# A change to a kernel

A Trainium2 kernel in raw Bass. Each change is traced through the code before it is run; then its result is given, and at the end why.

## The inputs

From the reference program:

~~~python
D_MODEL = 1024
BATCH = 1
SEQ = 256
DEPTH = 2
CHUNK = 64
N_MIXERS = 2
HG_HEADS = 8
HG_KEY = 128
HG_VAL = D_MODEL // HG_HEADS
HG_KEY_TOT = HG_HEADS * HG_KEY
SW_Q_HEADS = 16
SW_KV_HEADS = 4
SW_HEAD_DIM = D_MODEL // SW_Q_HEADS
SW_GROUP = SW_Q_HEADS // SW_KV_HEADS
WINDOW = 128
WINDOW_CHUNKS = WINDOW // CHUNK
ROPE_THETA = 500000.0
ROPE_DIM = SW_HEAD_DIM // 4
D_FF = 2816
FFN_RES_WEIGHT = 0.5
NORM_EPS = 1e-6
N_ADA = 9
N_HGRN = (DEPTH + 1) // 2
N_SWA = DEPTH // 2
kernel_name = "hybrid_hgrn2_swa_sink_macaron_adaln"
_drawn_inputs = setup_inputs
def setup_inputs(seed: int = 0) -> dict:
    key = jax.random.key(seed)
    ks = jax.random.split(key, 24)
    D = D_MODEL
    def w(k, shape, fan_in):
        return jax.random.normal(k, shape, jnp.float32) * fan_in ** -0.5
    def small(k, shape, s=0.02):
        return jax.random.normal(k, shape, jnp.float32) * s
    offsets = jax.random.randint(ks[2], (BATCH, 1), 0, 64) * CHUNK
    positions = (offsets + jnp.arange(SEQ, dtype=jnp.int32)[None, :]).astype(jnp.int32)
    return {
        "x": jax.random.normal(ks[0], (BATCH, SEQ, D), jnp.float32),
        "c": jax.random.normal(ks[1], (BATCH, D), jnp.float32),
        "positions": positions,
        "ada_w": w(ks[3], (DEPTH, D, N_ADA * D), D),
        "ada_b": small(ks[4], (DEPTH, N_ADA * D)),
        "norm_g": 1.0 + small(ks[5], (DEPTH, 3, D)),
        "ffn1_w_gu": w(ks[6], (DEPTH, D, 2 * D_FF), D),
        "ffn1_w_down": w(ks[7], (DEPTH, D_FF, D), D_FF),
        "ffn2_w_gu": w(ks[8], (DEPTH, D, 2 * D_FF), D),
        "ffn2_w_down": w(ks[9], (DEPTH, D_FF, D), D_FF),
        "hg_w_in": w(ks[10], (N_HGRN, D, 2 * HG_KEY_TOT + 2 * D), D),
        "hg_lower_bounds": small(ks[11], (DEPTH + 1, HG_KEY_TOT), 0.1),
        "hg_norm_g": 1.0 + small(ks[12], (N_HGRN, D)),
        "hg_w_out": w(ks[13], (N_HGRN, D, D), D),
        "sw_w_qkv": w(ks[14], (N_SWA, D, (SW_Q_HEADS + 2 * SW_KV_HEADS) * SW_HEAD_DIM), D),
        "sw_b_qkv": small(ks[15], (N_SWA, (SW_Q_HEADS + 2 * SW_KV_HEADS) * SW_HEAD_DIM)),
        "sw_sinks": jax.random.normal(ks[16], (N_SWA, SW_Q_HEADS), jnp.float32),
        "sw_w_out": w(ks[17], (N_SWA, SW_Q_HEADS * SW_HEAD_DIM, D), SW_Q_HEADS * SW_HEAD_DIM),
        "sw_b_out": small(ks[18], (N_SWA, D)),
        "final_norm_g": 1.0 + small(ks[19], (D,)),
    }
def setup_inputs(seed=0):
    import zlib
    import numpy as np
    out = dict(_drawn_inputs(seed))
    spreads = {}
    factors = {'norm_g': 3.182,
     'hg_lower_bounds': 8.0,
     'hg_norm_g': 8.0,
     'sw_b_qkv': 5.114,
     'sw_sinks': 64.0,
     'sw_b_out': 28.519,
     'final_norm_g': 8.316}
    for name, (base, spread) in spreads.items():
        noise = np.random.default_rng([zlib.crc32(name.encode()), seed]).standard_normal(out[name].shape)
        drawn = base * np.exp(spread * noise) if base else spread * noise
        out[name] = __import__('jax').numpy.asarray(drawn.astype(out[name].dtype))
    for name, factor in factors.items():
        out[name] = (out[name] * factor).astype(out[name].dtype)
    return out
~~~

## The kernel

This version passes the check below. Parts that the changes do not touch are left out, as marked.

~~~python
from contextlib import ExitStack
import numpy as np
import concourse.bass as bass
from concourse import mybir
ALU = mybir.AluOpType
ACT = mybir.ActivationFunctionType
AX = mybir.AxisListType.X
F32 = mybir.dt.float32
F32R = mybir.dt.float32r
I32 = mybir.dt.int32
U8 = mybir.dt.uint8
P = 128
D = 1024
T = 256
KT = D // P
TG = T // P
# ... lines 17 to 24 left out
CH = 64
NP_HG = 4
# ... lines 27 to 42 left out
ADA_SWA = 65
# ... lines 44 to 91 left out
def trunk(nc, x, c, positions, ada_w, ada_b, norm_g, ffn1_w_gu, ffn1_w_down, ffn2_w_gu, ffn2_w_down,
# ... lines 93 to 96 left out
    with ExitStack() as ctx:
        def sb(name, shape, dt=F32):
            return ctx.enter_context(nc.sbuf_tensor(name, shape, dt))
        def sem(name):
            return ctx.enter_context(nc.semaphore(name))
# ... lines 102 to 105 left out
        xT = sb("xT", [P, KT, T])
        h_hi = sb("h_hi", [P, KT, T], F32R)
        h_lo = sb("h_lo", [P, KT, T], F32R)
        mix = sb("mix", [P, KT, T])
# ... lines 110 to 132 left out
        gcol = sb("gcol", [P, KT])
# ... lines 134 to 136 left out
        sink = sb("sink", [P, KT])
        sink_all = sb("sink_all", [P, 2 * KT])
# ... lines 139 to 143 left out
        at_0 = sb("at_0", [P, 4, T])
        stat = sb("stat", [P, 2, 8, 4])
        psum = [ctx.enter_context(nc.psum_tensor(f"bank{i}", [P, 512], F32)) for i in range(8)]
# ... lines 147 to 154 stand in the diff
        w_lo_ready = sem("w_lo_ready")
        w_used = sem("w_used")
        ada_step = sem("ada_step")
# ... lines 158 to 173 left out
        x_ready = sem("x_ready")
# ... lines 175 to 185 left out
        proj_read = sem("proj_read")
        gates_used = sem("gates_used")
# ... lines 188 to 193 left out
        osd_ready = sem("osd_ready")
        o_normed = sem("o_normed")
        mix_hi = sem("mix_hi")
# ... lines 197 to 202 stand in the diff
        s_max = sem("s_max")
        p_exp = sem("p_exp")
        p_norm = sem("p_norm")
        pt_mm = sem("pt_mm")
        pt_copied = sem("pt_copied")
        o_mm = sem("o_mm")
# ... lines 209 to 230 left out
        def y_wait(eng, b, m):
            m |= 1
            if b in (2, 5):
                eng.wait_ge(w_used, 2 * (UNIT_BASE["hgrn"] + 16 if b == 2 else UNIT_BASE["swa"] + 6) + m + 1)
# ... lines 235 to 251 left out
        def _(sp):
            def load_unit(u, src, i=0, k=KT, free_at=None):
                slot, turn = even(u, i)
# ... lines 255 to 313 left out
            def ffn_stream(n):
                first = 3 if n == 1 else 2
# ... lines 316 to 351 left out
            sp.dma_start(out[0].rearrange("(g p) d -> p g d", p=P),
                         mix[:, :, :].rearrange("p (g a) t -> p g (a t)", g=TG)).then_inc(stored, 16)
# ... lines 354 to 361 left out
        rq_t, rk_t = m512[0:4], m512[4:6]
        vt_t, vmix_t = m512[6], m512[7]
# ... lines 364 to 369 stand in the diff
            return raw_cols(slot)[:, :, half * P:(half + 1) * P]
        def ring_half(ring, slot, kind):
            v = ring[:, slot, :]
            return v if kind == "D" else v.rearrange("p (k c) -> p k c", k=KT)
        def split_hi(act, job, unit, half, kind, i=0):
            slot, turn = even(unit, i)
            act.wait_ge(raw_landed[slot], 16 * (turn + 1))
            if job >= JOBS:
                act.wait_ge(w_used, job + 12 * i - JOBS + 1)
            nc.scalar.activation(ring_half(w_hi, job % JOBS, kind), raw_half(slot, half, kind), ACT.Copy)\
                .then_inc(w_hi_ready, 1)
        def split_lo(dve, job, unit, half, kind, i=0):
            slot = unit % RAW
            dve.wait_ge(w_hi_ready, job + 12 * i + 1)
            ins = nc.vector.tensor_tensor(ring_half(w_lo, job % JOBS, kind), raw_half(slot, half, kind),
                                          ring_half(w_hi, job % JOBS, kind).bitcast(F32), ALU.subtract)
            ins.then_inc(w_lo_ready, 1)
# ... lines 387 to 402 left out
        def unit_jobs(u):
            return [(2 * u, u, 0, "C"), (2 * u + 1, u, 1, "C")]
# ... lines 405 to 430 left out
        def ada_before(n, it, hf_):
            if (it, hf_) == (0, 0):
                return None, 0
# ... lines 434 to 440 stand in the diff
        def r_bank(r):
            return 4 + RING_AT[("R", r)] % 2
        def p_block(b):
            return p_t[b % 2][:, :, :].rearrange("p a (b t) -> p (a b) t", b=2)
        def pt_block(b):
            return pt_t[b % 2][:, :, :].rearrange("p a (b t) -> p (a b) t", b=2)
# ... lines 447 to 453 left out
        def _(act):
            link = [0]
            def linked(ins):
                link[0] += 1
                ins.then_inc(act_link, 1)
                act.wait_ge(act_link, link[0])
# ... lines 460 to 466 left out
            def ada_rows():
                for a in range(ADA_PE):
                    act.wait_ge(ada_pe, a + 1)
                    nc.scalar.activation(ada_row[:, a, :], psum[a][0:1, 0:T], ACT.Copy).then_inc(ada_row_read, 1)
            def stage_part(b):
# ... lines 472 to 474 left out
                for m in range(KT):
                    act.wait_ge(x_ready, 8 * b + m + 1)
                    if b or m >= 4:
                        act.wait_ge(ss_done, 8 * b + m - 3)
                    nc.scalar.activation(sq[:, m % 4, :], xT[:, m, :], ACT.Square).then_inc(sq_ready, 1)
# ... lines 480 to 506 left out
            def out_evac(m):
                act.wait_ge(out_t, 2 * m + 2)
                dst = mix[:, :, :].rearrange("p (g a) t -> p g (a t)", g=TG)[:, :, m * P:(m + 1) * P]
                nc.scalar.activation(dst, psum[m % 4][:, 0:T].rearrange("p (g t) -> p g t", g=TG), ACT.Copy)\
                    .then_inc(out_copied, 2)
            def ffn_half(n, it, hf_, i=0):
# ... lines 513 to 520 left out
                nc.scalar.activation(a_hi[:, hf_, :], act_f[:, hf_, :], ACT.Copy).then_inc(a_hi_ready, 1)
# ... lines 522 to 531 left out
            def hgrn():
                u = UNIT_BASE["hgrn"]
                evac = [0]
                act.wait_ge(lb_ready, 1)
                def proj_evac(w):
                    bank = psum[w % 4][:, :].rearrange("p (a t) -> p a t", a=2)
                    act.wait_ge(w_used, 2 * (u + w + 1))
                    if w < 12 and w % 3 == 2:
# ... lines 540 to 542 left out
                        nc.scalar.activation(v_t[p % 2][:, :, :], bank, ACT.Copy).then_inc(proj_read, 1)
                        return
                    if evac[0]:
                        act.wait_ge(gates_used, evac[0])
                    if w >= 12 or w % 3 == 0:
                        evac[0] += 1
                        if w:
                            act.wait_ge(fk_ready, min(w // 3, NP_HG))
# ... lines 551 to 555 left out
                    ins.then_inc(proj_read, 1)
                    if w < 12 and w % 3 == 1:
                        p = w // 3
                        act.wait_ge(proj_read, w + 1)
                        if p >= 2:
                            act.wait_ge(chain_mm, STEP_AT[(p - 2, 7)] + 1)
                        for hh in range(2):
                            j = 2 * p + hh
                            nc.scalar.activation(f_t[p % 2][:, hh, :], sg_t[0][:, hh, :], ACT.Identity,
                                                 scale=oml[:, j:j + 1], bias=lb[:, j:j + 1])
# ... lines 566 to 575 stand in the diff
                        if ws != w:
                            continue
                        if s == "O":
# ... lines 579 to 581 left out
                            nc.scalar.activation(o_t[:, :, :], chain_bank(c_), ACT.Copy)
                            nc.scalar.activation(osd_t[:, :, :], chain_bank(c_), ACT.Square)\
                                .then_inc(osq_ready, 1)
                        if s == "S":
# ... lines 586 to 596 stand in the diff
            def swa():
                u = UNIT_BASE["swa"]
                def evac(w):
                    if w == 1:
# ... lines 601 to 607 stand in the diff
                    for t in range(2):
                        nc.scalar.activation(raw_t[i % 2][:, t, :], bank[:, t * T:(t + 1) * T], ACT.Identity,
                                             bias=vec[:, col + t:col + t + 1]).then_inc(sw_evac, 1)
                def softmax(b):
                    n = b % 4
                    keys = CH if n == 0 else 2 * CH
                    act.wait_ge(s_max, b + 1)
                    if b >= 2:
                        act.wait_ge(pt_mm, b - 1)
                    for j in range(4):
                        nc.scalar.activation(p_block(b)[:, j, 0:keys], psum[s_bank(b)][:, j * P:j * P + keys],
                                             ACT.Exp, scale=0.125, bias=stat[:, b % 2, 2, j:j + 1],
                                             accum_out=stat[:, b % 2, 4, j:j + 1]).then_inc(p_exp, 1)
                    nc.scalar.activation(stat[:, b % 2, 5, :], stat[:, b % 2, 3, :], ACT.Exp).then_inc(p_exp, 1)
                def pt_copy(b):
                    keys = CH if b % 4 == 0 else 2 * CH
                    act.wait_ge(pt_mm, b + 1)
                    if b >= 2:
                        act.wait_ge(o_mm, b - 1)
# ... lines 627 to 651 stand in the diff
            ffn(0)
            stage_part(1)
# ... lines 654 to 664 left out
        def _(pe):
            def product(dst, hi, lo, rhi, rlo, first, last, group=False):
                nc.tensor.matmul(dst, hi, rhi, start=first, stop=False, skip_group_check=group)
                nc.tensor.matmul(dst, hi, rlo, start=False, stop=False, skip_group_check=group)
                return nc.tensor.matmul(dst, lo, rhi, start=False, stop=last, skip_group_check=group)
            def w_tiles(job, k):
                s = job % JOBS
                return w_hi[:, s, k * P:(k + 1) * P], w_lo[:, s, k * P:(k + 1) * P]
# ... lines 673 to 685 left out
            def ada_reduce(a, step=0, i=0):
                pe.wait_ge(ada_step, 8 * made(a) + 8 * step * i + 8)
                if made(a):
                    pe.wait_ge(ada_out, made(a) + step * i)
                col = 2 * (a % 2)
                for t in range(2):
                    ins = nc.tensor.matmul(psum[ADA_BANK][:, col + t:col + t + 1],
                                           acc[:, a % 2, t * P:(t + 1) * P], ones[:, 0:1], start=True, stop=True)
                ins.then_inc(ada_sum, 1)
# ... lines 695 to 722 left out
            def gate_up(n, it, hf_, i=0):
# ... lines 724 to 730 left out
                for k in range(KT):
                    if it == 0 and hf_ == 0:
                        pe.wait_ge(h_lo_ready, h_count(b) + k + 1)
                    for t in range(2):
                        hi, lo = w_tiles(jg + t, k)
                        ins = product(psum[4 + hf_][:, t * T:(t + 1) * T], hi, lo, h_hi[:, k, :], h_lo[:, k, :],
                                      k == 0 and t == 0, k == KT - 1, group=True)
                ins.then_inc(w_used, 2)
            def down(n, it, hf_, i=0, first=False, last=False):
# ... lines 740 to 742 left out
                pe.wait_ge(w_lo_ready, job + 12 * i + 1)
                pe.wait_ge(a_lo_ready, g + 4 * i + 1)
                for m in range(KT):
                    hi, lo = w_tiles(job, m)
                    ins = product(y_acc(m), hi, lo, a_hi[:, hf_, :], a_lo[:, hf_, :], first and m % 2 == 0, last,
                                  group=True)
                    if last:
                        ins.then_inc(y_done, 1)
                if last:
                    pe.wait_ge(y_done, 8 * Y_STAGES.index((1, 3, 4, 6)[n]) + 8)
                    pe.sem_inc(w_used, 1)
                else:
                    ins.then_inc(w_used, 1)
# ... lines 756 to 765 left out
            def ffn(n):
# ... lines 767 to 771 left out
                iteration(n, NIT - 1)
                down(n, NIT - 1, 1, last=True)
# ... lines 774 to 781 stand in the diff
                            pe.wait_ge(h_lo_ready, h_count(b) + k + 1)
# ... lines 783 to 791 stand in the diff
                for g in range(TG):
                    tok = slice(g * P, (g + 1) * P)
                    for k in range(KT):
                        wh = w_hi[:, s:s + 2, k * P:(k + 1) * P]
                        wl = w_lo[:, s:s + 2, k * P:(k + 1) * P]
# ... lines 797 to 817 stand in the diff
                    if c_ >= 3:
                        _, pp, prev = STEPS[c_ - 3]
                        if prev == "O":
                            pe.wait_ge(osq_ready, pp + 1)
                        elif prev == "S":
                            pe.wait_ge(osd_ready, pp + 1)
                        else:
                            pe.wait_ge(chain_read_dve, sum(x_[2] not in ("O", "S") for x_ in STEPS[:c_ - 2]))
                    bank = chain_bank(c_)
                    q, k = q_t[p % 2], k_t[p % 2]
                    if s == "D":
                        pe.wait_ge(gates_used, p + 1)
# ... lines 830 to 835 left out
                    elif s == "O":
                        pe.wait_ge(chain_read_dve, 9 * (p + 1))
                        pe.wait_ge(proj_read, 3 * p + 3)
# ... lines 839 to 848 left out
                    else:
# ... lines 850 to 852 left out
                        for hh in range(2):
# ... lines 854 to 857 left out
                            for g in range(TG):
                                ins = nc.tensor.matmul(bank[:, 0, (hh * TG + g) * 64:(hh * TG + g + 1) * 64],
                                                       kl[:, hh, g * P:(g + 1) * P], ql[:, hh, g * 64:(g + 1) * 64],
# ... lines 861 to 866 stand in the diff
                        if w < 12 and w % 3 == 2:
                            proj_tokens(u + w, psum[w % 4])
                        else:
                            proj(u + w, psum[w % 4], 1, w == 0)
                    for c_, (ws, p, s) in enumerate(STEPS):
                        if ws == w:
# ... lines 873 to 879 stand in the diff
                    if i < 2:
                        return
                    kind, j = RING45[i - 2]
                    if kind in "CR":
                        pe.wait_ge(rope_done, j + 1)
                    else:
                        pe.wait_ge(p_exp, 5 * (j + 1))
                def rotate(r):
                    pe.wait_ge(sw_evac, 2 * max(r, 1))
                    for what in ("C", "R") if r < 2 else ("R",):
                        ring_wait(RING_AT[(what, r)])
                        bank = psum[4 + RING_AT[(what, r)] % 2]
# ... lines 892 to 900 left out
                    ins.then_inc(rope_mm, 1)
                def scores(b):
# ... lines 903 to 920 stand in the diff
                    pe.wait_ge(p_norm, b + 1)
                    if b >= 2:
                        pe.wait_ge(pt_copied, b - 1)
                    elif b == 0:
                        pe.wait_ge(ada_out, made(ADA_LAST))
                    for jj in range(4):
                        ins = nc.tensor.transpose(psum[6 + b % 2][0:keys, jj * P:(jj + 1) * P],
                                                  p_block(b)[:, jj, 0:keys], con[:, K_ID:K_ID + P])
                    ins.then_inc(pt_mm, 1)
                def outputs(b):
                    jh, n = b // 4, b % 4
# ... lines 932 to 977 stand in the diff
            mean_squares(2)
            ffn(1)
# ... lines 980 to 995 left out
        def _(dve):
            link = [0]
            def linked(ins):
                link[0] += 1
                ins.then_inc(dve_link, 1)
                dve.wait_ge(dve_link, link[0])
# ... lines 1002 to 1007 left out
            for t, (dst, n) in enumerate(((adab[:, 0:72], 72), (adab[:, 72:144], 72), (vec[:, :], C_ROWS))):
                dve.wait_ge(stage_t, 3)
                nc.vector.tensor_copy(dst, psum[4][:, t * P:t * P + n]).then_inc(vec_ready, 1)
# ... lines 1011 to 1014 left out
            for r in range(3):
                nc.vector.tensor_tensor(small[:, r, :], lbr[:, r, :], small[:, 3, :], ALU.subtract)\
                    .then_inc(const_set, 1)
            dve.wait_ge(const_set, 6)
# ... lines 1019 to 1026 stand in the diff
            linked(nc.vector.tensor_scalar(xr[:, 1, :], xr[:, 1, :], MAGIC, None, ALU.subtract))
            parts = (6.28125, 0.0019340515136718750, float(2 * np.pi - 6.28125 - 0.0019340515136718750))
            for part in parts:
                linked(nc.vector.scalar_tensor_tensor(out=xr[:, 0, :], in0=xr[:, 1, :], scalar=-part,
# ... lines 1031 to 1034 left out
            nc.vector.tensor_scalar(xr[:, 0, :], xr[:, 0, :], float(np.pi / 2), None, ALU.add).then_inc(angle, 1)
            def ada_steps(a, step=0, i=0):
                place, landed = ada_place(a)
                w = place.rearrange("p (k c) -> p k c", k=KT)
                def one(k):
                    if k == 0:
                        dve.wait_ge(landed, 16 * ada_turn(a) + 8 * step * i)
                        nc.vector.tensor_scalar(acc[:, a % 2, :], w[:, 0, :], c_act[:, 0:1], None, ALU.mult)\
                            .then_inc(ada_step, 1)
                        return
                    dve.wait_ge(ada_step, 8 * made(a) + 8 * step * i + k)
                    nc.vector.scalar_tensor_tensor(out=acc[:, a % 2, :], in0=w[:, k, :], scalar=c_act[:, k:k + 1],
                                                   in1=acc[:, a % 2, :], op0=ALU.mult, op1=ALU.add).then_inc(ada_step, 1)
                return one
            def ada_finish(a, step=0, i=0):
                dve.wait_ge(ada_sum, made(a) + step * i + 1)
                col = 2 * (a % 2)
                at = bass.ds(2 * a + 2 * step * i, 2)
                nc.vector.tensor_tensor(adac[:, at], psum[ADA_BANK][:, col:col + 2], adab[:, at], ALU.add)\
                    .then_inc(ada_out, 1)
            dve.wait_ge(c_ready, 1)
            for a in range(ADA_PE, ADA_START):
                if a == ADA_PE:
                    for m in range(KT):
                        dve.wait_ge(y_done, (m | 1) + 1)
                        nc.vector.tensor_copy(xT[:, m, :], y_acc(m)).then_inc(x_ready, 1)
                one = ada_steps(a)
# ... lines 1062 to 1072 left out
            def stage_part(b):
# ... lines 1074 to 1088 left out
                    nc.vector.tensor_copy(scol[:, :], vec[:, C_FINAL:C_FINAL + KT]).then_inc(cols_ready, 1)
                dve.wait_ge(cols_ready, b + 1)
                if b == 5:
# ... lines 1092 to 1102 stand in the diff
                dve.wait_ge(x_ready, 8 * b + 8)
                if b == 0:
                    for j in stage_jobs(b, KT - 1):
                        split_lo(dve, *j)
# ... lines 1107 to 1113 left out
                for m in range(KT + 1):
# ... lines 1115 to 1121 left out
                    if m and b < 6:
                        dve.wait_ge(hf_ready, g)
                        sh = shift_col(b) + m - 1
                        nc.vector.scalar_tensor_tensor(out=h_lo[:, m - 1, :], in0=xr[:, (m - 1) % 4, :],
                                                       scalar=adac[:, sh:sh + 1],
                                                       in1=h_hi[:, m - 1, :].bitcast(F32), op0=ALU.add,
                                                       op1=ALU.subtract).then_inc(h_lo_ready, 1)
                for j in stage_jobs(b, "end"):
                    split_lo(dve, *j)
            def ffn_half(n, it, hf_, i=0):
                jobs = ffn_splits(n, it, hf_)
                a, step = ada_of(n, it, hf_)
                one = ada_steps(a, step, i) if a is not None else None
# ... lines 1135 to 1171 left out
            def hgrn():
# ... lines 1173 to 1214 left out
                def take(c_, p, s):
# ... lines 1216 to 1218 left out
                    bank = chain_bank(c_)
# ... lines 1220 to 1229 left out
                    else:
                        h = 1 << s
                        n = 64 // h
                        dst = at[:, :, 0, :].rearrange("p q (n b h) -> p q n b h", b=2, h=h)[:, :, :, 1, :]
# ... lines 1234 to 1241 left out
                def normed(p):
                    dve.wait_ge(osd_ready, p + 1)
                    linked(nc.vector.reciprocal(osd_t[:, :, :], osd_t[:, :, :]))
                    for hh in range(2):
                        j = 2 * p + hh
                        ins = nc.vector.scalar_tensor_tensor(out=mix[:, j, :], in0=o_t[:, hh, :],
                                                             scalar=vec[:, C_HGN + j:C_HGN + j + 1],
                                                             in1=osd_t[:, hh, :], op0=ALU.mult, op1=ALU.mult)
                        if hh == 0:
# ... lines 1251 to 1260 stand in the diff
                        one = ada_steps(a)
                        for k in range(KT):
                            one(k)
# ... lines 1264 to 1272 left out
                    for c_, (ws, p, s) in enumerate(STEPS):
                        if ws == w and s not in ("O", "S"):
# ... lines 1275 to 1285 stand in the diff
            def swa():
                u = UNIT_BASE["swa"]
                def rope(r):
                    src = psum[4 + RING_AT[("C", r)] % 2][:, :].rearrange("p (a t) -> p a t", a=2) if r < 2 \
                        else raw_t[(r - 1) % 2]
                    dst = rk_t[r] if r < 2 else rq_t[r - 2]
                    cb = cosb[:, :].unsqueeze(1).broadcast_to([P, 2, T])
                    sb_ = sinb[:, :].unsqueeze(1).broadcast_to([P, 2, T])
                    dve.wait_ge(rope_mm, r + 1)
                    if r:
                        dve.wait_ge(rope_done, r)
# ... lines 1297 to 1304 stand in the diff
                        vt_t[:, :, :], psum[2][:, :].rearrange("p (a t) -> p a t", a=2),
                        bv[:, :].unsqueeze(1).broadcast_to([P, 2, T]), ALU.add).then_inc(sw_v, 1)
                    dve.wait_ge(sw_v, 1)
                    nc.vector.tensor_copy(vmix_t[0:64, 0, :], vt_t[0:64, 1, :])
                    nc.vector.tensor_copy(vmix_t[64:P, 0, :], vt_t[64:P, 0, :]).then_inc(sw_v, 1)
                def bound(b):
                    jh, n = b // 4, b % 4
                    keys = CH if n == 0 else 2 * CH
                    st = stat[:, b % 2, :, :]
                    dve.wait_ge(s_mm, b + 1)
                    if b >= 2:
                        dve.wait_ge(p_exp, 5 * (b - 1))
                    snk = sink[:, 4 * jh:4 * jh + 4]
                    linked(nc.vector.tensor_reduce(
                        st[:, 0, :], psum[s_bank(b)][:, :].rearrange("p (j t) -> p j t", j=4)[:, :, 0:keys], AX,
                        ALU.max))
                    linked(nc.vector.scalar_tensor_tensor(out=st[:, 1, :], in0=st[:, 0, :], scalar=0.125, in1=snk,
                                                          op0=ALU.mult, op1=ALU.max))
                    nc.vector.tensor_scalar(st[:, 2, :], st[:, 1, :], -1.0, None, ALU.mult)
                    nc.vector.tensor_tensor(st[:, 3, :], snk, st[:, 1, :], ALU.subtract).then_inc(s_max, 1)
                def norm(b):
                    keys = CH if b % 4 == 0 else 2 * CH
                    st = stat[:, b % 2, :, :]
                    dve.wait_ge(p_exp, 5 * (b + 1))
                    linked(nc.vector.tensor_tensor(st[:, 6, :], st[:, 4, :], st[:, 5, :], ALU.add))
                    linked(nc.vector.reciprocal(st[:, 7, :], st[:, 6, :]))
# ... lines 1331 to 1356 stand in the diff
                    if b == 6:
                        for jp in range(2):
# ... lines 1359 to 1367 stand in the diff
                                        h_hi[:, 2 * jp:2 * jp + 2, :].bitcast(F32), ALU.subtract).then_inc(mix_lo, 1)
            stage_part(0)
# ... lines 1370 to 1375 left out
            nc.vector.tensor_scalar(oml[:, :], lb[:, :], -1.0, 1.0, ALU.mult, ALU.add).then_inc(lb_ready, 1)
# ... lines 1377 to 1405 left out
~~~

## The check

Each version is built for the chip and then run in the instruction-level simulator with its race detector on. The run must end, and the outputs must be finite and agree with the reference within bounds. A version can fail by a data race, a semaphore race, a deadlock, NaN or inf, wrong values, a read of memory that it has not written, or a refusal by the build. The simulator fills memory that was never written with NaN and refuses most reads of bytes that still belong to an earlier tile.

## Change 1, to the kernel above

~~~diff
--- before.py
+++ after.py
@@ -147,8 +147,6 @@
         SUMS, ADA_BANK = 7, 6
         def y_acc(m):
             return psum[m // 2][:, (m % 2) * T:(m % 2 + 1) * T]
-        def y_pair(m):
-            return psum[4 + (m // 2) % 2][:, (m % 2) * T:(m % 2 + 1) * T]
         raw_landed = [sem(f"raw_landed{i}") for i in range(RAW)]
         ada_landed = [sem(f"ada_landed{i}") for i in range(2)]
         w_hi_ready = sem("w_hi_ready")
@@ -197,6 +195,7 @@
         mix_lo = sem("mix_lo")
         sw_evac = sem("sw_evac")
         sw_v = sem("sw_v")
+        k_mixed = sem("k_mixed")
         rope_mm = sem("rope_mm")
         rope_done = sem("rope_done")
         s_mm = sem("s_mm")
@@ -364,6 +363,8 @@
         raw_t = m512[8:10]
         rope_t = m512[10:12]
         p_t, pt_t = m512[12:14], m512[14:16]
+        rkmix_t = at_0
+        Q_BANK = [3, 0, 2, 3]
         def raw_half(slot, half, kind):
             if kind == "D":
                 return raw[:, slot, half * HALF:(half + 1) * HALF]
@@ -434,7 +435,8 @@
             return ada_of(n, *((it, 0) if hf_ else (it - 1, 1)))
         def chain_bank(c_):
             return psum[(4, 5, 7)[c_ % 3]][:, :].rearrange("p (a t) -> p a t", a=2)
-        RING45 = [("C", 0), ("R", 0), ("C", 1)] + [("R", i) for i in range(1, 5)] + [("S", 0), ("R", 5)] + [("S", i) for i in range(1, 8)]
+        RING45 = [("C", 0), ("R", 0), ("C", 1), ("R", 1), ("R", 2), ("R", 3), ("S", 0), ("S", 1), ("R", 4), ("S", 2),
+                  ("R", 5)] + [("S", i) for i in range(3, 8)]
         RING_AT = {k: i for i, k in enumerate(RING45)}
         def s_bank(b):
             return 4 + RING_AT[("S", b)] % 2
@@ -566,10 +568,18 @@
                             ins = nc.scalar.activation(k_t[p % 2][:, hh, :], sg_t[1][:, hh, :], ACT.Copy,
                                                        scale=oml[:, j:j + 1])
                         ins.then_inc(fk_ready, 1)
+                def mix_round(p):
+                    act.wait_ge(gates_used, NP_HG + p + 1)
+                    nc.scalar.activation(h_hi[:, 2 * p:2 * p + 2, :], mix[:, 2 * p:2 * p + 2, :], ACT.Copy)\
+                        .then_inc(mix_hi, 1)
                 for w in range(18):
                     if w < 16:
                         for j in unit_jobs(u + w + 2):
                             split_hi(act, *j)
+                    if w == 16:
+                        act.wait_ge(w_used, 2 * (u + 16))
+                        for p in range(NP_HG - 1):
+                            mix_round(p)
                     if 1 <= w <= 16:
                         proj_evac(w - 1)
                     for c_, (ws, p, s) in enumerate(STEPS):
@@ -586,11 +596,7 @@
                             act.wait_ge(chain_mm, c_ + 1)
                             nc.scalar.activation(osd_t[:, :, :], chain_bank(c_), ACT.Sqrt, scale=8.0,
                                                  bias=eps_t[:, 0:1]).then_inc(osd_ready, 1)
-                act.wait_ge(w_used, 2 * (u + 16))
-                for p in range(NP_HG):
-                    act.wait_ge(gates_used, NP_HG + p + 1)
-                    nc.scalar.activation(h_hi[:, 2 * p:2 * p + 2, :], mix[:, 2 * p:2 * p + 2, :], ACT.Copy)\
-                        .then_inc(mix_hi, 1)
+                mix_round(NP_HG - 1)
                 for w in range(18, 20):
                     for j in unit_jobs(u + w):
                         split_hi(act, *j)
@@ -601,7 +607,7 @@
                         return
                     act.wait_ge(w_used, 2 * (u + w + 1))
                     i = w - 1 if w else 0
-                    bank = psum[0 if w == 0 else (2 + i) % 4]
+                    bank = psum[0 if w == 0 else Q_BANK[i - 1]]
                     col = C_BQ + (2 * (i - 1) if w else KT)
                     if i >= 2:
                         act.wait_ge(rope_done, i)
@@ -627,25 +633,43 @@
                     nc.scalar.activation(pt_t[b % 2][0:keys, :, :],
                                          psum[6 + b % 2][0:keys, :].rearrange("p (a t) -> p a t", a=2), ACT.Copy)\
                         .then_inc(pt_copied, 1)
-                for w in range(7):
-                    if w < 6:
-                        for j in unit_jobs(u + w + 2):
-                            split_hi(act, *j)
-                    if w >= 1:
-                        evac(w - 1)
-                for b in range(10):
-                    if b < 8:
-                        softmax(b)
-                    if 1 <= b < 9:
-                        pt_copy(b - 1)
-                    if b in (5, 9):
-                        for jp in range(2):
-                            o_split(4 * (b == 9) // 2 + jp, b)
-                for w in range(8, 10):
+                def k_mix(r):
+                    act.wait_ge(rope_done, r + 1)
+                    for t, chunk in enumerate((2, 1)):
+                        ins = nc.scalar.activation(rkmix_t[:, 2 * r:2 * r + 2, t * CH:(t + 1) * CH],
+                                                   rk_t[r][:, :, chunk * CH:(chunk + 1) * CH], ACT.Copy)
+                    ins.then_inc(k_mixed, 1)
+                def split_unit(w):
                     for j in unit_jobs(u + w):
                         split_hi(act, *j)
-            def o_split(jp, b):
-                act.wait_ge(o_mm, 4 if b == 5 else 8)
+                for w in range(4):
+                    split_unit(w + 2)
+                    if w:
+                        evac(w - 1)
+                    if w == 3:
+                        k_mix(0)
+                        k_mix(1)
+                evac(3)
+                split_unit(6)
+                evac(4)
+                split_unit(7)
+                softmax(0)
+                softmax(1)
+                evac(5)
+                pt_copy(0)
+                for b in range(2, 8):
+                    softmax(b)
+                    pt_copy(b - 1)
+                    if b == 5:
+                        for jp in range(2):
+                            o_split(jp)
+                pt_copy(7)
+                for jp in range(2, 4):
+                    o_split(jp)
+                split_unit(8)
+                split_unit(9)
+            def o_split(jp):
+                act.wait_ge(o_mm, 4 * (jp // 2) + 4)
                 nc.scalar.activation(h_hi[:, 2 * jp:2 * jp + 2, :], psum[jp][:, :].rearrange("p (a t) -> p a t", a=2),
                                      ACT.Copy).then_inc(mix_hi, 1)
             stage_part(0)
@@ -774,8 +798,8 @@
                 last = ada_of(n, NIT - 1, 1)[0]
                 if last is not None:
                     ada_reduce(last)
-            def proj(unit, bank, b, first):
-                for t in range(2):
+            def proj(unit, bank, b, first, tiles=(0, 1)):
+                for t in tiles:
                     pe.wait_ge(w_lo_ready, 2 * unit + t + 1)
                     for k in range(KT):
                         if first and t == 0:
@@ -783,9 +807,7 @@
                         hi, lo = w_tiles(2 * unit + t, k)
                         ins = product(bank[:, t * T:(t + 1) * T], hi, lo, h_hi[:, k, :], h_lo[:, k, :],
                                       k == 0, k == KT - 1)
-                    if t == 0:
-                        ins.then_inc(w_used, 1)
-                ins.then_inc(w_used, 1)
+                    ins.then_inc(w_used, 1)
             def proj_tokens(unit, bank):
                 pe.wait_ge(w_lo_ready, 2 * unit + 2)
                 s = (2 * unit) % JOBS
@@ -797,21 +819,18 @@
                         ins = product(bank[:, g * T:(g + 1) * T], h_hi[:, k, tok], h_lo[:, k, tok], wh, wl,
                                       k == 0, k == KT - 1)
                 ins.then_inc(w_used, 2)
-            def out_proj(u, b):
-                r = 4 * (b == 5)
-                for mp in range(4):
-                    unit = u + mp
-                    for t in range(2):
-                        m = 2 * mp + t
-                        pe.wait_ge(w_lo_ready, 2 * unit + t + 1)
-                        if mp >= 2 and t == 0:
-                            pe.wait_ge(x_ready, 8 * b + 2 * (mp - 1))
-                        for k in range(KT):
-                            if m == 0:
-                                pe.wait_ge(mix_lo, r + k // 2 + 1)
-                            hi, lo = w_tiles(2 * unit + t, k)
-                            ins = product(y_pair(m), hi, lo, h_hi[:, k, :], h_lo[:, k, :], k == 0, k == KT - 1)
-                        ins.then_inc(w_used, 1)
+            def out_part(u, b, m, ks):
+                unit, t = u + m // 2, m % 2
+                if 0 in ks:
+                    pe.wait_ge(w_lo_ready, 2 * unit + t + 1)
+                for k in ks:
+                    if m == 0 or k == ks[0]:
+                        pe.wait_ge(mix_lo, 4 * (b == 5) + k // 2 + 1)
+                    hi, lo = w_tiles(2 * unit + t, k)
+                    ins = product(y_acc(m), hi, lo, h_hi[:, k, :], h_lo[:, k, :], k == 0 and t == 0, k == KT - 1,
+                                  group=True)
+                if KT - 1 in ks:
+                    ins.then_inc(w_used, 1)
             def hgrn():
                 u = UNIT_BASE["hgrn"]
                 def chain(c_, p, s):
@@ -861,6 +880,10 @@
                                                        start=True, stop=True)
                     ins.then_inc(chain_mm, 1)
                 for w in range(18):
+                    if w >= 16:
+                        pe.wait_ge(proj_read, w - 3)
+                        for m in (2 * w - 32, 2 * w - 31):
+                            out_part(u + 16, 2, m, range(2 * NP_HG - 2))
                     if w < 16:
                         if w >= 4:
                             pe.wait_ge(proj_read, w - 3)
@@ -873,7 +896,11 @@
                             chain(c_, p, s)
                     if w in HG_ADA:
                         ada_reduce(ADA_HGRN + HG_ADA.index(w))
-                out_proj(u + 16, 2)
+                for m in range(4):
+                    out_part(u + 16, 2, m, range(2 * NP_HG - 2, KT))
+                pe.wait_ge(proj_read, 16)
+                for m in range(4, KT):
+                    out_part(u + 16, 2, m, range(KT))
             def swa():
                 u = UNIT_BASE["swa"]
                 def ring_wait(i):
@@ -903,18 +930,17 @@
                     jh, n = b // 4, b % 4
                     ring_wait(RING_AT[("S", b)])
                     pe.wait_ge(rope_done, 4 + 2 * jh)
-                    key_runs = {0: [(0, 64)], 1: [(0, 128)], 2: [(128, 64), (64, 64)], 3: [(128, 128)]}[n]
-                    for jj in range(4):
-                        j = 4 * jh + jj
+                    if n == 2:
+                        pe.wait_ge(k_mixed, jh + 1)
+                    keys = {0: slice(0, CH), 1: slice(0, 2 * CH), 2: slice(0, 2 * CH), 3: slice(2 * CH, 4 * CH)}[n]
+                    for rr in range(2):
                         for hh in range(2):
                             half = slice(64 * hh, 64 * hh + 64)
-                            col = jj * P
-                            for k0, kn in key_runs:
-                                ins = nc.tensor.matmul(psum[s_bank(b)][half, col:col + kn],
-                                                       rq_t[j // 2][half, j % 2, n * CH:(n + 1) * CH],
-                                                       rk_t[j // 4][half, (j // 2) % 2, k0:k0 + kn],
-                                                       start=True, stop=True)
-                                col += kn
+                            k = rkmix_t[half, 2 * jh + rr, keys] if n == 2 else rk_t[jh][half, rr, keys]
+                            q = rq_t[2 * jh + rr][half, :, :].rearrange("p a t -> p (a t)")[:, n * P:(n + 1) * P]
+                            col = (2 * rr + hh) * P
+                            ins = nc.tensor.matmul(psum[s_bank(b)][:, col:col + keys.stop - keys.start], q, k,
+                                                   start=True, stop=True)
                     ins.then_inc(s_mm, 1)
                 def turn(b):
                     keys = CH if b % 4 == 0 else 2 * CH
@@ -932,46 +958,60 @@
                     keys = CH if n == 0 else 2 * CH
                     pe.wait_ge(pt_copied, b + 1)
                     pe.wait_ge(sw_v, 2)
-                    for jj in range(4):
-                        j = 4 * jh + jj
-                        g = j // 2
+                    for rr in range(2):
+                        r = 2 * jh + rr
                         if n == 2:
-                            v = vmix_t[:, 0, g * 64:(g + 1) * 64]
+                            v = vmix_t[:, 0, r * 64:(r + 1) * 64]
                         else:
-                            v = vt_t[0:keys, n // 2, g * 64:(g + 1) * 64]
+                            v = vt_t[0:keys, n // 2, r * 64:(r + 1) * 64]
                         for hh in range(2):
-                            ins = nc.tensor.matmul(psum[j // 2][64 * hh:64 * hh + 64,
-                                                                (j % 2) * T + n * CH:(j % 2) * T + (n + 1) * CH],
-                                                   v, pt_block(b)[0:keys, jj, 64 * hh:64 * hh + 64],
-                                                   start=True, stop=True)
+                            dst = psum[r][64 * hh:64 * hh + 64, :].rearrange("p (a t) -> p a t", a=2)
+                            ins = nc.tensor.matmul(dst[:, :, n * CH:(n + 1) * CH], v,
+                                                   pt_block(b)[0:keys, 2 * rr + hh, :].rearrange(
+                                                       "p (a t) -> p a t", a=2), start=True, stop=True)
                     ins.then_inc(o_mm, 1)
+                def q_tile(i, t):
+                    proj(u + 2 + i, psum[Q_BANK[i]], 4, False, (t,))
                 proj(u, psum[0], 4, True)
                 ada_reduce(ADA_SWA)
                 proj_tokens(u + 1, psum[2])
                 rotate(0)
                 rotate(1)
                 ada_reduce(ADA_SWA + 1)
-                for i in range(4):
-                    if i == 1:
-                        pe.wait_ge(sw_evac, 2)
-                    if i == 3:
-                        pe.wait_ge(sw_v, 1)
-                    proj(u + 2 + i, psum[(3 + i) % 4], 4, False)
-                    if i:
-                        rotate(1 + i)
-                    if i < 2:
-                        ada_reduce(ADA_SWA + 2 + i)
+                q_tile(0, 0)
+                q_tile(0, 1)
+                ada_reduce(ADA_SWA + 2)
+                pe.wait_ge(sw_evac, 2)
+                q_tile(1, 0)
+                q_tile(1, 1)
+                rotate(2)
+                ada_reduce(ADA_SWA + 3)
+                pe.wait_ge(sw_v, 1)
+                q_tile(2, 0)
+                rotate(3)
+                q_tile(2, 1)
                 scores(0)
+                pe.wait_ge(sw_evac, 4)
+                q_tile(3, 0)
+                scores(1)
+                rotate(4)
+                q_tile(3, 1)
+                turn(0)
+                scores(2)
                 rotate(5)
-                scores(1)
-                turn(0)
-                for b in range(2, 10):
-                    if b < 8:
-                        scores(b)
-                    if b - 1 < 8:
-                        turn(b - 1)
+                for b in range(2, 9):
+                    turn(b - 1)
                     outputs(b - 2)
-                out_proj(u + 6, 5)
+                    if b < 7:
+                        scores(b + 1)
+                    if b >= 6:
+                        out_part(u + 6, 5, b - 6, range(4))
+                out_part(u + 6, 5, 3, range(4))
+                outputs(7)
+                for m in range(4):
+                    out_part(u + 6, 5, m, range(4, KT))
+                for m in range(4, KT):
+                    out_part(u + 6, 5, m, range(KT))
             ffn(0)
             mean_squares(1)
             hgrn()
@@ -1019,8 +1059,8 @@
             dve.wait_ge(x_in, 16 * 4)
             for t in range(2):
                 half = slice(64 * t, 64 * t + 64)
-                linked(nc.vector.tensor_copy(sink[half, :],
-                                             sink_all[half, :].rearrange("p (j t) -> p t j", t=2)[:, t, :]))
+                linked(nc.vector.tensor_copy(sink[half, :].rearrange("p (r h) -> p r h", h=2),
+                                             sink_all[half, :].rearrange("p (r a h) -> p a r h", a=2, h=2)[:, t]))
             linked(nc.vector.tensor_copy(cosb[:, :], sinb[:, :].bitcast(I32)))
             linked(nc.vector.tensor_scalar(xr[:, 0, :], cosb[:, :], con[:, K_FREQ:K_FREQ + 1], None, ALU.mult))
             linked(nc.vector.tensor_scalar(xr[:, 1, :], xr[:, 0, :], float(0.5 / np.pi), MAGIC, ALU.mult, ALU.add))
@@ -1092,11 +1132,10 @@
                     linked(nc.vector.tensor_tensor(small[:, 5, :], gcol[:, :], vec[:, C_BO:C_BO + KT], ALU.mult))
                 for m in range(KT if b else 0):
                     y_wait(dve, b, m)
-                    y = y_pair(m) if b in (2, 5) else y_acc(m)
                     if b == 5:
                         linked(nc.vector.tensor_scalar(xT[:, m, :], xT[:, m, :], small[:, 5, m:m + 1], None,
                                                        ALU.add))
-                    nc.vector.scalar_tensor_tensor(out=xT[:, m, :], in0=y, scalar=gcol[:, m:m + 1],
+                    nc.vector.scalar_tensor_tensor(out=xT[:, m, :], in0=y_acc(m), scalar=gcol[:, m:m + 1],
                                                    in1=xT[:, m, :], op0=ALU.mult, op1=ALU.add).then_inc(x_ready, 1)
                     for j in stage_jobs(b, m):
                         split_lo(dve, *j)
@@ -1251,10 +1290,18 @@
                             linked(ins)
                     ins.then_inc(o_normed, 1)
                     dve.wait_ge(o_normed, p + 1)
+                def mix_rest(p):
+                    dve.wait_ge(mix_hi, p + 1)
+                    nc.vector.tensor_tensor(h_lo[:, 2 * p:2 * p + 2, :], mix[:, 2 * p:2 * p + 2, :],
+                                            h_hi[:, 2 * p:2 * p + 2, :].bitcast(F32), ALU.subtract)\
+                        .then_inc(mix_lo, 1)
                 for w in range(19):
                     if w < 16:
                         for j in unit_jobs(u + w + 2):
                             split_lo(dve, *j)
+                    if w == 16:
+                        for p in range(NP_HG - 1):
+                            mix_rest(p)
                     one = None
                     if w in HG_ADA:
                         a = ADA_HGRN + HG_ADA.index(w)
@@ -1275,11 +1322,7 @@
                             make(c_, p, s)
                     if one:
                         ada_finish(a)
-                for p in range(NP_HG):
-                    dve.wait_ge(mix_hi, p + 1)
-                    nc.vector.tensor_tensor(h_lo[:, 2 * p:2 * p + 2, :], mix[:, 2 * p:2 * p + 2, :],
-                                            h_hi[:, 2 * p:2 * p + 2, :].bitcast(F32), ALU.subtract)\
-                        .then_inc(mix_lo, 1)
+                mix_rest(NP_HG - 1)
                 for w in range(18, 20):
                     for j in unit_jobs(u + w):
                         split_lo(dve, *j)
@@ -1297,8 +1340,15 @@
                     nc.vector.tensor_tensor(rope_t[0][:, :, :], src[:, :, :], cb, ALU.mult)
                     linked(nc.vector.tensor_tensor(
                         rope_t[1][:, :, :], psum[r_bank(r)][:, :].rearrange("p (a t) -> p a t", a=2), sb_, ALU.mult))
-                    nc.vector.tensor_tensor(dst[:, :, :], rope_t[0][:, :, :], rope_t[1][:, :, :], ALU.add)\
-                        .then_inc(rope_done, 1)
+                    if r < 2:
+                        ins = nc.vector.tensor_tensor(dst[:, :, :], rope_t[0][:, :, :], rope_t[1][:, :, :], ALU.add)
+                    else:
+                        by_chunk = dst[:, :, :].rearrange("p a t -> p (a t)")\
+                            .rearrange("p (n a c) -> p a n c", a=2, c=CH)
+                        ins = nc.vector.tensor_tensor(
+                            by_chunk, rope_t[0][:, :, :].rearrange("p a (n c) -> p a n c", c=CH),
+                            rope_t[1][:, :, :].rearrange("p a (n c) -> p a n c", c=CH), ALU.add)
+                    ins.then_inc(rope_done, 1)
                 def evac_v():
                     dve.wait_ge(w_used, 2 * (u + 2))
                     nc.vector.tensor_tensor(
@@ -1331,26 +1381,31 @@
                     blk = p_block(b)[:, :, 0:keys]
                     nc.vector.tensor_tensor(blk, blk, st[:, 7, :].unsqueeze(2).broadcast_to([P, 4, keys]), ALU.mult)\
                         .then_inc(p_norm, 1)
-                for w in range(7):
-                    if w < 6:
-                        for j in unit_jobs(u + w + 2):
-                            split_lo(dve, *j)
-                    if w < 4:
-                        one = ada_steps(ADA_SWA + w)
-                        for k in range(KT):
-                            one(k)
-                        if w == 1:
-                            rope(0)
-                            evac_v()
-                            rope(1)
-                        ada_finish(ADA_SWA + w)
-                    if w >= 4:
-                        rope(w - 2)
+                def split_unit(w):
+                    for j in unit_jobs(u + w):
+                        split_lo(dve, *j)
+                for w in range(4):
+                    split_unit(w + 2)
+                    one = ada_steps(ADA_SWA + w)
+                    for k in range(KT):
+                        one(k)
+                    if w == 1:
+                        rope(0)
+                        evac_v()
+                        rope(1)
+                    ada_finish(ADA_SWA + w)
+                rope(2)
+                split_unit(6)
+                rope(3)
+                split_unit(7)
                 bound(0)
+                norm(0)
+                bound(1)
+                rope(4)
+                norm(1)
+                bound(2)
                 rope(5)
-                bound(1)
-                norm(0)
-                for b in range(2, 9):
+                for b in range(3, 9):
                     if b < 8:
                         bound(b)
                     norm(b - 1)
@@ -1359,9 +1414,8 @@
                             o_lo(jp)
                 for jp in range(2, 4):
                     o_lo(jp)
-                for w in range(8, 10):
-                    for j in unit_jobs(u + w):
-                        split_lo(dve, *j)
+                split_unit(8)
+                split_unit(9)
             def o_lo(jp):
                 dve.wait_ge(mix_hi, 4 + jp + 1)
                 nc.vector.tensor_tensor(h_lo[:, 2 * jp:2 * jp + 2, :], psum[jp][:, :].rearrange("p (a t) -> p a t", a=2),
~~~

### Trace

1. Hunks in order.
- `y_pair` goes; `y_acc` (banks 0-3) serves both output projections.
- `k_mixed` is new. `rkmix_t = at_0` and `Q_BANK = [3, 0, 2, 3]` are new. `RING45` is reordered.
- ACT hgrn: `mix_round(0..2)` moves to w=16, round 3 stays after the loop.
- ACT swa: `evac` takes its bank from `Q_BANK`, `k_mix` is added, and the schedule is unrolled.
- PE: `proj` gains `tiles`, and `out_part` replaces `out_proj`, split over k.
- PE swa: `scores` uses 128-column q, `outputs` uses 128-column p, and the order changes.
- DVE: `sink` layout, `y_acc` in the stage, `mix_rest`, chunk-major q in `rope`, new order.

2. Ring of banks 4/5. Indices: C0 0, R0 1, C1 2, R1 3, R2 4, R3 5, S0 6, S1 7, R4 8, S2 9, R5 10, S3 11, S4 12, S5 13, S6 14, S7 15. PE issues rotate 0-3, scores 0, scores 1, rotate 4, scores 2, rotate 5, scores 3-7, which is the same order. `ring_wait`: S0 needs rope_done 3, S1 needs 4, R4 needs p_exp 5, S2 needs p_exp 10, R5 needs rope_done 5, S3 needs p_exp 15, S4 needs rope_done 6, S7 needs p_exp 30. Each names the bank's previous user, so reuse is guarded.

3. Q banks. Is any overwritten before it is read? q_tile(0) writes bank 3. q_tile(1) writes bank 0 after `pe.wait_ge(sw_evac, 2)` (K read). q_tile(2) writes bank 2 after `sw_v` 1 (V read). q_tile(3) writes bank 3 after `sw_evac` 4, which is evac(2), reader of q_tile(0). On ACT, evac(2) gives i=1 and Q_BANK[0]=3; evac(5) gives i=4 and Q_BANK[3]=3. Both sides agree. Splitting a unit around a rotation is harmless: t=1's `start` clears bits after t=0's group has ended.

4. Does swa deadlock? Walk of the three queues.
- DVE w=0..3 needs PE's ada_reduce. The fourth follows rotate(2), which needs sw_evac 4 = evac(2) on ACT at w=3. That precedes `k_mix(0)`, which needs rope_done 1; DVE gives it at w=1.
- ACT evac(3) needs q_tile(1) and rope_done 2; then split 6. DVE: rope(2), split_lo 6, rope(3). PE's rotate(3) needs sw_evac 6, given.
- evac(4) needs q_tile(2,1) and rope_done 3, given. Split 7 waits for `job - JOBS + 1`. JOBS is in a left-out line. With 6, job 2u+15 asks w_used 2u+10, already met by evac(4). With 4 it would ask 2u+12, q_tile(3,1), which stands behind rotate(4) and p_exp 5, a cycle. The `12 * i` stride and `s:s + 2` slice fit either number, so this stays open.
- With 6: softmax(0) follows bound(0); norm(0) and bound(1) give softmax(1); rotate(4) has sw_evac 8 and p_exp 5; q_tile(3,1) releases evac(5); turn(0) has p_norm 1; scores(2) has p_exp 10 and k_mixed 1; rotate(5) has sw_evac 10 and rope_done 5.

5. Steady part. PE b=2: turn(1), outputs(0), scores(3). ACT b=2: softmax(2) (s_max 3, pt_mm 1), pt_copy(1) (pt_mm 2). DVE b=3: bound(3), norm(2). PE b=5: outputs(3) gives o_mm 4, and ACT at b=5 runs o_split(0,1) after pt_copy(4). DVE b=6: norm(5), then o_lo. PE b=6: turn(5) needs p_norm 6; outputs(4); scores(7) needs p_exp 30; out_part m=0 needs mix_lo 5, 6. Last: outputs(7) needs pt_copied 8, and pt_copy(7) needs o_mm 6. No cycle here.

6. May out_part(m=0..3) write banks 0, 1 while attention runs? outputs for jh=0 used those banks. Their readers are o_split(0,1) and o_lo(0,1), and m=0 waits for mix_lo 6 before k=2, but 5 at k=0: bank 0 is read by jp=0 only. Bank 1 is first written by m=2, after 6. outputs(4..7) use banks 2, 3, and m=4..7 come after m=0 waited for mix_lo 8. The h_hi overwrite follows all q tiles through o_mm 4.

7. Accumulation in `out_part`: `k == 0 and t == 0` clears the bank once. The PSUM page of the Trainium skill says a matmul without the flag overwrites where the bit is clear, so t=1 begins right and both tiles keep their partial sums until k 4..7 (or 6, 7). No other start falls into that bank between.

8. Score layout. rope writes q as n*128 + a*64 + c, through `"p (n a c) -> p a n c"`; scores takes n*128..+128. Row = a*64+c, column block 2rr+hh, head = 4r+2a+hh. sink puts head 4r+2a+h at half a, column 2r+h, and `sink[:, 4*jh:4*jh+4]` picks 2rr+hh. outputs sends columns a, c to psum[r], half hh, column a*256+n*64, i.e. tile 2r+a. K head is r = 2jh+rr. All agree.

9. n=2 keys: k_mix places chunk 2, then chunk 1; vmix holds tokens 128-191, then 64-127. Same order. at_0 [P,4,T] covers 2r..2r+1 and columns 0..127, written before k_mixed, and only those are read. rk_t is complete at rope_done r+1.

10. New matmul shape in scores: hh=0 contracts partitions 0-63 and hh=1 64-127, and both now write all 128 partitions of one bank, at disjoint columns. Before, each half wrote its own partitions. The skill's PSUM page warns that different row tiles writing one bank × quadrant at once collide on the chip. Does the check see it? Bytes are disjoint, all are on one engine's queue, and the TensorE page has matmuls start and complete in order. Whether the simulator models overlap of row tiles is not shown. This remains a real hazard on silicon and a possible B here.

11. hgrn tail. PE w=16: proj_read 13 frees bank 0 (proj 12), w=17: 14 frees bank 1; 16 frees banks 2, 3. ACT w=16 waits `w_used` 2(u+16) before overwriting h_hi, and h_lo follows mix_hi. mix_round(2) needs gates_used 7. In the earlier version evac(15), at ACT's w=16 before that step's chain work, also waited for gates_used 7, so 7 does not hang on later ACT steps. On DVE it must come before mix_rest at w=16, hence by w=15; those lines are left out. evac(14) is at ACT's w=15, so that position is plausible.

12. Stage readers: `y_wait` waits for the odd tile of the pair, so DVE reads bank m//2 only once both groups in it have ended; `w_used` rises in m order. Dropping the x_ready waits loses nothing, as four banks no longer recycle.

13. raw_t: evac i=3 needs rope_done 3 (r=2 read raw_t[1]), i=4 needs 4. stat and p_t waits are unchanged, and bound(2) needs p_exp 5. By_chunk has three free dims; no operand is illegal.

14. Weighing: layouts, banks and counts close. The riskiest new access is out_part into banks 0/1 during attention, closed by the `mix_lo` wait. Open are the row tiles sharing a bank (B), JOBS and the gate position (D); none is certain from printed lines. The forecast is a pass, with moderate doubt.

Verdict before the run: it passes the check (chance of passing: 70 in 100).

### Result

The version failed with a data race.

~~~text
PsumBankConflict: PSUM bank conflict (core 0): PE WRITE(bank4) and the earlier PE WRITE(bank4) both use PSUM bank 4, partitions 0-31, and nothing orders them: the earlier instruction is PE instruction #6348 and engine PE is only synchronized with PE instructions through #6323. PSUM collision: two Tensor Engine matmuls from different row tiles (stationary operands at SBUF partitions 0 and 64, tiling mode 64x128) write the same PSUM bank quadrant (partitions 0-127 and 0-127) without ordering. The PE array runs different row tiles of one tiling mode concurrently; on trn2 this is NRT error 1004 (PSUM_COLLISION) at 4 or more fp32 columns per matmul and silently wrong sums at 1-2 columns.
Prior Instruction I-6461 :  PE Matmult wait:S[rope_done]>=4 out=[dt.float32@bank4_set:[[512, 128], [1, 64]]] in=[dt.float32@hf_set:[[1024, 64], [1, 64]], dt.float32@sq_set:[[1024, 64], [1, 128]]] start_tensor_calc=True stop_tensor_calc=True tile_size=(64, 128) tile_position=(0, 0) 
Current Instruction I-6462 :  PE Matmult out=[dt.float32@bank4_set+128:[[512, 128], [1, 64]]] in=[dt.float32@hf_set+65536:[[1024, 64], [1, 64]], dt.float32@sq_set+65536:[[1024, 64], [1, 128]]] start_tensor_calc=True stop_tensor_calc=True tile_size=(64, 128) tile_position=(64, 0) 
~~~

## Trying a fix

Step 10 found it: I-6461 and I-6462 are the `hh` 0 and 1 matmuls of `scores(0)`, row tiles 0 and 64, both writing all partitions of `bank4` unordered. A repair can complete the first row tile before the second; grouping by `hh` then takes one wait per block.

~~~diff
--- before.py
+++ after.py
@@ -197,4 +197,5 @@
         sw_v = sem("sw_v")
         k_mixed = sem("k_mixed")
+        s_half = sem("s_half")
         rope_mm = sem("rope_mm")
         rope_done = sem("rope_done")
@@ -934,6 +935,6 @@
                         pe.wait_ge(k_mixed, jh + 1)
                     keys = {0: slice(0, CH), 1: slice(0, 2 * CH), 2: slice(0, 2 * CH), 3: slice(2 * CH, 4 * CH)}[n]
-                    for rr in range(2):
-                        for hh in range(2):
+                    for hh in range(2):
+                        for rr in range(2):
                             half = slice(64 * hh, 64 * hh + 64)
                             k = rkmix_t[half, 2 * jh + rr, keys] if n == 2 else rk_t[jh][half, rr, keys]
@@ -942,4 +943,7 @@
                             ins = nc.tensor.matmul(psum[s_bank(b)][:, col:col + keys.stop - keys.start], q, k,
                                                    start=True, stop=True)
+                        if hh == 0:
+                            ins.then_inc(s_half, 1)
+                            pe.wait_ge(s_half, b + 1)
                     ins.then_inc(s_mm, 1)
                 def turn(b):
~~~

Each block now runs both matmuls of row tile 0, waits for `s_half` to reach `b + 1`, then runs row tile 64. Matmuls complete in order, so the count covers both. Columns, `s_mm` and all ring counts stay. The wait depends only on PE's own earlier matmul, so it adds no cycle. The remaining risk is a hidden fault beyond the first score block: the half-finished `out_part` groups, `JOBS`, or the unrolled order. A pass is more likely than not. Chance of passing: 82 in 100.

The patched version passed the check.

The run confirms that completing the `hh == 0` pair before the `hh == 1` pair removes the collision, and that no second fault stood behind it in this check; the patched version was not run on a chip. The patch cures the fault. It gives up the overlap of the two row tiles within each score block and keeps the 128-column q. The printed code shows no other place that the change made and that needs mending: in `outputs` both values of `hh` contract the same partitions.

## Why change 1 failed

The rule that decides the case: different row tiles of one tiling mode may not write one PSUM bank × quadrant unordered, whichever columns they write. The PSUM page of the Trainium skill states it, and queue order does not supply the order. Before the change each half wrote `psum[s_bank(b)][half, ...]`, so the two row tiles kept to different quadrants. At 64 and 128 columns a chip would be harmed too; not run.

The trace in hindsight. Step 10 stood at the right lines and even gave the rule, then left it open with "Bytes are disjoint, all are on one engine's queue" and in-order completion, and step 14 left it as merely possible. Disjoint columns do not matter, since the PSUM page counts by bank × quadrant and says of row tiles that it is "up to software to ensure synchronization between them". In the printed code, the removed `psum[s_bank(b)][half, col:col + kn]` beside the added `[:, col:...]`, with no wait between, showed the protection go.

The hang over `JOBS` in step 4 and the one over the gate position in step 11 did not occur in the patched version, whose patch leaves those places alone.

To carry over. When a change lets matmuls from different row tiles of one tiling mode write the same PSUM bank and quadrant, check that one has completed before the other starts, for example by a completion wait, or give them different banks or quadrants. Disjoint columns and queue order do not suffice.
